# A change to a kernel

A Trainium2 kernel in raw Bass. Each change is traced through the code before it is run; then its result is given, and at the end why.

## The inputs

From the reference program:

~~~python
D_MODEL = 1024
BATCH = 1
SEQ = 512
DEPTH = 2
MLA_HEADS = 8
MLA_Q_LORA = 256
MLA_KV_LORA = 128
MLA_NOPE = 64
MLA_ROPE = 32
MLA_V = 64
MLA_WIDTH = MLA_HEADS * MLA_V
DIFF_HEADS = 4
DIFF_HEAD_DIM = 64
DIFF_WIDTH = DIFF_HEADS * 2 * DIFF_HEAD_DIM
DIFF_ROT = DIFF_HEAD_DIM // 4
ROPE_THETA = 500000.0
Q_BLOCK = 128
DEEPNORM_ALPHA = (2 * DEPTH) ** 0.25
DEEPNORM_BETA = (8 * DEPTH) ** -0.25
LN_EPS = 1e-5
RMS_EPS = 1e-6
IN_SPLITS = (MLA_Q_LORA, MLA_KV_LORA, MLA_ROPE, MLA_WIDTH,
             DIFF_WIDTH, DIFF_WIDTH, DIFF_WIDTH, DIFF_WIDTH, 2 * D_MODEL)
IN_COLS = sum(IN_SPLITS)
SSM_WIDTH = 512
SSM_GROUP = 16
SSM_GROUPS = SSM_WIDTH // SSM_GROUP
SSM_STATE = 64
LOG_DT_MIN = math.log(1e-3)
LOG_DT_MAX = math.log(1e-1)
ATTN_HEADS = 8
HEAD_DIM = 64
ATTN_WIDTH = ATTN_HEADS * HEAD_DIM
D_FF = 2816
FFN_RES = 0.5
N_SUB = 3
IN_WIDTH = SSM_WIDTH + 3 * ATTN_WIDTH + ATTN_HEADS + 2 * D_MODEL
_drawn_inputs = setup_inputs
def setup_inputs(seed=0):
    out = dict(first_inputs(seed))
    for name, value in second_inputs(seed + 1).items():
        if name != "x":
            out[name + "_2"] = value
    return out
def setup_inputs(seed=0):
    import zlib
    import numpy as np
    out = dict(_drawn_inputs(seed))
    spreads = {}
    factors = {'g_q': 8.0,
     'w_q_up': 3.417,
     'g_kv': 8.0,
     'w_kv_up': 3.075,
     'diff_lambda': 2.829,
     'g_diff': 8.0,
     'w_branch_a': 3.06,
     'b_merge': 8.0,
     'mod_b_2': 2.9,
     'norm_pre_2': 4.306,
     'norm_post_2': 5.621,
     'ssm_a_re_2': 200.0,
     'ssm_a_im_2': 65.64,
     'ssm_log_dt_2': 80.832,
     'ssm_b_re_2': 118.52,
     'ssm_b_im_2': 114.736,
     'ssm_c_re_2': 126.632,
     'ssm_c_im_2': 125.856}
    for name, (base, spread) in spreads.items():
        noise = np.random.default_rng([zlib.crc32(name.encode()), seed]).standard_normal(out[name].shape)
        drawn = base * np.exp(spread * noise) if base else spread * noise
        out[name] = __import__('jax').numpy.asarray(drawn.astype(out[name].dtype))
    for name, factor in factors.items():
        out[name] = (out[name] * factor).astype(out[name].dtype)
    return out
~~~

## The kernel

This version passes the check below. Parts that the changes do not touch are left out, as marked.

~~~python
import math
import numpy as np
import concourse.bass as bass
from concourse import mybir
from contextlib import ExitStack
F32 = mybir.dt.float32
F32R = mybir.dt.float32r
ALU = mybir.AluOpType
ACT = mybir.ActivationFunctionType
AX = mybir.AxisListType
P = 128
D = 1024
T = 512
DEPTH = 2
KT = D // P
TT = T // P
HA, QL, KVL, NOPE, ROPE, VH = 8, 256, 128, 64, 32, 64
# ... lines 18 to 26 left out
C_KR = QL + KVL
C_GA = C_KR + ROPE
C_QD = C_GA + AW
C_KD = C_QD + DW
C_VD = C_KD + DW
C_GB = C_VD + DW
C_G = C_GB + DW
RING = 4
BLK = 1024
SW, SG, SN, SP_ = 512, 16, 16, 64
NG = SW // SG
HF = 8
FF = 2816
FT = FF // P
# ... lines 41 to 43 left out
NSUB = 3
# ... lines 45 to 47 left out
class Count:
    def __init__(self, sem):
        self.sem, self.n = sem, 0
    def mark(self, ins):
        ins.then_inc(self.sem, 1)
        self.n = self.n + 1
    def done(self, eng, ins):
        self.mark(ins)
        eng.wait_ge(self.sem, self.n)
# ... lines 57 to 82 left out
        self.hi = [mem(f"w_hi{s}", [P, BLK], F32R) for s in range(RING)]
# ... lines 84 to 86 left out
        self.hi_done, self.lo_done, self.used = sem("w_hi_done"), sem("w_lo_done"), sem("w_used")
# ... lines 88 to 105 left out
    nc.tensor.matmul(out, wl, xh, start=start, stop=False)
    nc.tensor.matmul(out, wh, xl, start=False, stop=False)
    return nc.tensor.matmul(out, wh, xh, start=False, stop=stop)
# ... lines 109 to 111 left out
def values(nc, pe, ring, b0, xh, xl, out, after=None):
# ... lines 113 to 132 left out
        last = nc.tensor.matmul(out[:, t * P:(t + 1) * P], r[:, t:t + 1].broadcast_to([P, P]), ident, start=True, stop=True)
    return last
def first_block(nc, mem, consts, ring, bank, xT, xh, xl, l, w_in, g_q, w_q_up, g_kv, w_kv_up,
                diff_lambda, g_diff, w_branch_a, w_branch_b, b_merge, w_out, ln_gamma, ln_beta,
                lam_dram, c, mod_w, mod_cols):
    ident, rot_a, rot_d, rope_dram, ones, eps = consts
    ctx = ExitStack()
    sems = []
    def sem(name):
        sems.append(ctx.enter_context(nc.semaphore(name)))
        return sems[-1]
    V_GQ, V_GKV, V_GD, V_BM, V_LG, V_LB, V_C, NV = 0, 2, 3, 4, 20, 28, 36, 44
# ... lines 145 to 160 left out
    VA = mem("VA", [P, TT, AW], F32)
    VD = mem("VD", [P, TT, DW], F32)
    QD = mem("QD", [P, HD, T], F32)
    KD = mem("KD", [P, HD, T], F32)
    SG = mem("SG", [P, 2 * TT, T], F32)
# ... lines 166 to 168 left out
    sq = mem("sq", [P, 3, T], F32, over="PTr1")
# ... lines 170 to 194 left out
    acc = mem("acc", [P, T], F32, over="PTr0")
# ... lines 196 to 198 left out
    evac = [sem(f"evacuated{b}") for b in range(8)]
# ... lines 200 to 209 left out
    s_root, s_spread = sem("root_ready"), sem("root_spread")
    s_ctanh, s_mused, s_mturn = sem("c_tanh"), sem("mod_used"), sem("mod_turned")
    s_mload = [sem(f"mod_load{i}") for i in range(len(mraw))]
    s_dve, s_act = sem("dve_step"), sem("act_step")
    B_QD, B_KD, B_UP, B_VD, B_GA, B_GB, B_F = 4, 8, 12, 16, 20, 24, 28
    B_T = B_F + 3 * NG1
    B_BB = B_T + 3
# ... lines 217 to 247 left out
    FIRST_CH = 20
    slot_of = [i % 5 for i in range(FIRST_CH)] + [5 + i % 3 for i in range(24)] + [3 + i % 5 for i in range(28)]
    before = [max((d for d in range(i) if slot_of[d] == slot_of[i]), default=-1) for i in range(NCH)]
    load_at, at = [], 0
    for i in range(NCH):
        first = B_VD + 2 if before[i] < 0 and i < 3 else B_VD + 9 if before[i] < 0 and i < FIRST_CH else B_GB + 8
        if before[i] < 0 and i > FIRST_CH + 3:
            first = B_BB + 9
        at = max(at, first if before[i] < 0 else chunk_at[before[i]] + 9)
# ... lines 257 to 260 left out
    used, turn = [0] * 8, {}
    def hold(label, b):
        turn[label] = (b, used[b])
        used[b] += 1
# ... lines 265 to 270 left out
    for label, b in (("sum_lat", 4), ("rkr", 6), ("root_q", 5), ("root_kv", 7)):
# ... lines 272 to 315 left out
    for i, label in enumerate(order):
# ... lines 317 to 322 left out
    for i, label in enumerate(order):
# ... lines 324 to 326 left out
    for label, b in ((("mod", NGR - 5), 4), (("mod", NGR - 4), 5), (("out", 4), 6), (("mod", NGR - 3), 7), (("out", 5), 4),
                     (("mod", NGR - 2), 5), (("out", 6), 6), (("out", 7), 7), (("mod", NGR - 1), 4), ("mean", 5), ("var", 6)):
        hold(label, b)
    def free(pe, label):
        b, k = turn[label]
        if k:
            pe.wait_ge(evac[b], k)
        return bank[b]
    def held(label):
        return bank[turn[label][0]]
    def read(ins, label):
        return ins.then_inc(evac[turn[label][0]], 1)
    def wait_read(eng, label):
        b, k = turn[label]
        eng.wait_ge(evac[b], k + 1)
# ... lines 342 to 352 left out
    def _(sp):
        def source(n):
            if n < B_UP:
                first = ([0, P, 2 * P, C_KR - NOPE] + [C_QD + m * P for m in range(4)] + [C_KD + m * P for m in range(4)])[n]
# ... lines 357 to 364 left out
            ap, first = {"ga": (w, C_GA), "gb": (w, C_GB), "g1": (w, C_G), "g2": (w, C_G + D),
                         "ba": (wba, 0), "bb": (wbb, 0), "out": (wo, 0)}[kind]
            return ap[:, :, first + m * P:first + (m + 1) * P]
        def modulation(i):
            slot, first = slot_of[i], i // 4 * 512
# ... lines 370 to 406 left out
    def _(pe):
# ... lines 408 to 410 left out
        def product(out, n, s, kt, x, x_lo, wait=None, m=P):
            wh, wl = weights(n, s)
            for k in range(kt):
                if wait is not None:
                    pe.wait_ge(wait, k + 1)
                c = slice(k * P, k * P + m)
                last = mm3(nc, out, wh[:, c], wl[:, c], x[:, k, :], x_lo[:, k, :], k == 0, k == kt - 1)
            return last
# ... lines 419 to 437 left out
        def swap(i, src, rot, rows=slice(0, P)):
# ... lines 439 to 522 left out
        def attend_a(h, k):
# ... lines 524 to 528 left out
            ins = nc.tensor.matmul(out[r, :], VA[:, k, h * VH:(h + 1) * VH], PTr[h % 2][:, k, :],
# ... lines 530 to 550 left out
        def attend_d(h, k):
# ... lines 552 to 555 left out
            ins = nc.tensor.matmul(out[:, :], VD[:, k, h * P:(h + 1) * P], PTr[h % 2][:, k, :],
# ... lines 557 to 620 left out
        for i, label in enumerate(("mean", "var")):
# ... lines 622 to 631 left out
    def _(act):
        def hi(n):
            if n < B_END:
                split_hi(nc, act, ring, n, n // 4, n % 4, width(n))
        def copy(dst, label, src, scale=1.0):
# ... lines 637 to 653 left out
        for q, dst, b0, scale in (("qd", QD, B_QD, DH ** -0.5), ("kd", KD, B_KD, 1.0)):
# ... lines 655 to 703 left out
        def exp_d(j):
            for m in range(2):
                act.wait_ge(s_nm, NA + 2 * j + m + 1)
                act.wait_ge(s_tr, NA + max(j - 1, 0))
                read(nc.scalar.activation(PX[2 * (j % 2) + m][:, :], held(("sd", j, m))[:, :], ACT.Exp,
                                          bias=nmax[:, 1, 2 * j + m:2 * j + m + 1],
# ... lines 710 to 717 left out
        def gate(n):
# ... lines 719 to 722 left out
            if kind in ("g1", "g2"):
# ... lines 724 to 728 left out
                read(nc.scalar.activation((G2 if kind == "g2" else G1)[m][:, :], held((kind, m))[:, :], ACT.Tanh, scale=0.5,
                                          bias=half_b[:, i:i + 1]), (kind, m))
# ... lines 731 to 758 left out
    def _(dve):
        step = Count(s_dve)
        V = nc.vector
# ... lines 762 to 810 left out
        for i, label in enumerate(("root_q", "root_q", "root_kv")):
            wait_read(dve, ("lat", i))
            dve.wait_ge(s_spread, i // 2 + 1)
            ins = V.scalar_tensor_tensor(cT[:, i, :], cT[:, i, :], vcol[:, V_GQ + i:V_GQ + i + 1],
# ... lines 815 to 831 left out
        def chunk(i):
# ... lines 833 to 835 left out
            for k in range(2):
                w = mraw[slot][:, k * 512:(k + 1) * 512]
                cc = cs[:, 2 * (i % 4) + k:2 * (i % 4) + k + 1]
                if i % 4 == k == 0:
                    ins = V.tensor_scalar(macc[:, :], w, cc, None, ALU.mult)
                else:
                    ins = V.scalar_tensor_tensor(macc[:, :], w, cc, macc[:, :], ALU.mult, ALU.add)
# ... lines 843 to 904 left out
        def taken(n):
            kind, m = filler(n)
            if kind == "gb":
                gated(4 + m)
            if kind == "ba":
                dve.wait_ge(ring.used, n + 1)
                wait_read(dve, ("g1", m))
                label = (kind, m)
                read(V.scalar_tensor_tensor(G1[m][:, :], G1[m][:, :], 1.0, held(label)[:, :], ALU.add, ALU.mult), label)
                wait_read(dve, label)
            if kind == "bb":
                dve.wait_ge(ring.used, n + 1)
                wait_read(dve, ("g2", m))
                label = (kind, m)
                a, b = G1[m], G2[m]
                read(V.scalar_tensor_tensor(b[:, :], b[:, :], 1.0, held(label)[:, :], ALU.add, ALU.mult), label)
                wait_read(dve, label)
                step.done(dve, V.tensor_tensor(a[:, :], a[:, :], b[:, :], ALU.add))
                step.done(dve, V.tensor_scalar(MH[m][:, :], a[:, :], 0.5, None, ALU.mult))
                V.scalar_tensor_tensor(ML[m][:, :], a[:, :], 0.5, MH[m][:, :].bitcast(F32), ALU.mult, ALU.subtract).then_inc(s_m, 1)
                dve.wait_ge(s_m, m + 1)
# ... lines 926 to 988 left out
        at = {}
        def scaled(m):
            step.mark(V.tensor_tensor(xT[:, m, :], xT[:, m, :], lstd[:, :], ALU.mult))
            at[m] = step.n
# ... lines 993 to 1001 left out
    first, last = min(x.num for x in sems), max(x.num for x in sems)
# ... lines 1003 to 1015 left out
def second_block(nc, mem, consts, ring, bank, xT, xh, xl, l, mod_b, norm_pre,
                 norm_post, ffn_w_in, ffn_w_out, mix_w_in, forget_b, a_re, a_im, log_dt, b_re, b_im,
                 c_re, c_im, ssm_d, glu_w, attn_w_out, mix_w_out, mod_cols):
    ident, mask, ones, eps, u_dram, y_dram = consts
    ctx = ExitStack()
    sems = []
    def sem(name):
        sems.append(ctx.enter_context(nc.semaphore(name)))
# ... lines 1024 to 1029 left out
    modc = mem("modc", [P, NSUB, 3, KT], F32)
    pre_s = mem("pre_s", [P, NSUB, KT], F32)
    post_s = mem("post_s", [P, NSUB, KT], F32)
    prow = mem("prow", [P, P], F32)
    pcol = mem("pcol", [P, 3, GP], F32)
    ldt = mem("ldt", [P, 2], F32)
    Br, Bi = mem("Br", [P, GP, SG], F32), mem("Bi", [P, GP, SG], F32)
    fw = mem("fw", [P, KT, HF], F32)
# ... lines 1038 to 1044 stand in the diff
    ident_r, mask_r = mem("ident_r", [P, P], F32R, over="vrow2"), mem("mask_r", [P, P], F32R, over="prow")
    pick = mem("pick", [HF, HF], F32R)
    big = mem.at
# ... lines 1048 to 1053 stand in the diff
    Cr, Ci = mem("Cr", [P, GP, 9, SG], F32), mem("Ci", [P, GP, 9, SG], F32)
    Btr, Bti = mem("Btr", [P, GP, P], F32), mem("Bti", [P, GP, P], F32)
    Mt = mem("Mt", [P, NG, P], F32)
    T1r, T1i = mem("T1r", [P, GP, P], F32), mem("T1i", [P, GP, P], F32)
# ... lines 1058 to 1063 left out
    mem.at = big
# ... lines 1065 to 1082 left out
    VT = mem("VT", [P, TT, SW], F32, over="Cr")
    PTr = [mem(f"PT2{i}", [P, TT, T], F32, over="Btr", skip=i * 16 * T) for i in range(2)]
    OA = mem("OA", [P, 4, T], F32, over="Cr", skip=16 * T)
    oh, ol = mem("oh", [P, 4, T], F32R, over="Btr"), mem("ol", [P, 4, T], F32R, over="Bti")
    MH, ML = mem("MH2", [P, KT, T], F32R, over="QT2"), mem("ML2", [P, KT, T], F32R, over="Cr")
    fl = [mem(f"fl{i}", [HF, T], F32, over="acc2", skip=i * 4 * T) for i in range(2)]
    cum = fl[1]
    cum_h, cum_l = mem("cum_h", [HF, T], F32R, over="fl0"), mem("cum_l", [HF, T], F32R, over="fl1")
    nmax, rsum, rinv = (mem(x, [P, 32], F32, over="PWr", skip=128 * i) for i, x in enumerate(("nm2", "rs2", "ri2")))
# ... lines 1092 to 1103 stand in the diff
        turn[label] = (b, used[b])
        used[b] += 1
    def hold_loop(label, banks, times):
        turn[label] = {b: used[b] for b in banks}
        for b in banks:
# ... lines 1109 to 1118 stand in the diff
    for q in ("u", "k", "q"):
        for t in range(4):
            hold((q, t), t)
    hold("f", 4)
# ... lines 1123 to 1135 left out
        hold(("s", j), j % 3)
        hold(("t", j), 3 + j % 2)
        if j % TT == 0:
            hold(("o", j // TT), 5 + j // TT % 2)
# ... lines 1140 to 1150 stand in the diff
            pe.wait_ge(evac[b], k)
        return bank[b]
    def held(label):
        return bank[turn[label][0]]
    def read(ins, label):
        return ins.then_inc(evac[turn[label][0]], 1)
    def wait_read(eng, label):
        b, k = turn[label]
        eng.wait_ge(evac[b], k + 1)
    B_IN = (0, 44 + 32 + 16 + 32 + 8)
    B_OF = (B_IN[0] + 44, B_IN[1] + 44)
    B_U = B_OF[0] + 32
    B_K, B_Q, B_V, B_MG = B_U + 4, B_U + 8, B_U + 12, B_U + 16
    B_MO = B_MG + 32
    B_END = B_OF[1] + 32
    assert B_MO + 8 == B_IN[1]
    CUT = [0, 6, 12, 17, 22]
# ... lines 1168 to 1179 left out
    def _(sp):
        sp.dma_start(prow[0:GP, :], a_re[bass.ds(l, 1)].rearrange("a (g h) p -> (a g) (h p)", h=2)).then_inc(s["params_in"], 16)
        sp.dma_start(prow[GP:2 * GP, :], a_im[bass.ds(l, 1)].rearrange("a (g h) p -> (a g) (h p)", h=2)).then_inc(s["params_in"], 16)
        sp.dma_start(ldt[2 * GP:3 * GP, :], log_dt[bass.ds(l, 1)].rearrange("a (g h) -> (a g) h", h=2)).then_inc(s["params_in"], 16)
        for dst, ap in ((Br, b_re), (Bi, b_im)):
            sp.dma_start(dst[:, :, :], ap[bass.ds(l, 1)].rearrange("a (g h) p n -> (h p) (a g) n", h=2)).then_inc(s["params_in"], 16)
# ... lines 1186 to 1189 left out
        def ffn(sub):
            def hidden(i):
# ... lines 1192 to 1203 left out
        for first in (M_U, M_K, M_Q):
# ... lines 1205 to 1237 left out
    def _(pe):
# ... lines 1239 to 1241 left out
        def product(out, n, b, kt, x, x_lo, wait=None, off=0, k0=0, total=None, at=0):
            wh, wl = weights(n, b)
            total = total or kt
            for k in range(kt):
                if wait is not None:
                    pe.wait_ge(wait, at + k0 + k + 1)
                cc = slice(off + k * P, off + k * P + P)
                last = mm3(nc, out, wh[:, cc], wl[:, cc], x[:, k0 + k, :], x_lo[:, k0 + k, :],
                           k0 + k == 0, k0 + k == total - 1)
            return last
        def products(labels, n0, x, x_lo, at, banks=None):
            banks = banks or [free(pe, label) for label in labels]
            for k in range(KT):
                pe.wait_ge(s["h_split"], at + k + 1)
                for b in range(4):
                    wh, wl = weights(n0 + b, b) if k == 0 else (ring.hi[b], ring.lo[b])
                    cc = slice(k * P, k * P + P)
# ... lines 1259 to 1278 stand in the diff
                    n = i * 4 + (B_IN[sub] + b)
                    product(bank[b], n, b, KT, xh, xl).then_inc(ring.used, 1)
            for b in range(4):
                if turn[f"in{sub}"][b]:
                    pe.wait_ge(evac[b], turn[f"in{sub}"][b])
# ... lines 1284 to 1299 stand in the diff
        products([("u", t) for t in range(4)], B_U, xh, xl, 8)
        pe.wait_ge(s["c_rows"], 64)
        for i, label in enumerate(("crow_r", "crow_i")):
            out = free(pe, label)
            for t in range(4):
                last = nc.tensor.transpose(out[:, t * P:(t + 1) * P], crow[:, i, t, :, :].rearrange("p d c -> p (d c)"), ident[:, :])
            last.then_inc(s["c_turned"], 1)
        for q, b0 in (("k", B_K), ("q", B_Q)):
            for t in range(4):
                product(free(pe, (q, t)), b0 + t, t, KT, xh, xl).then_inc(ring.used, 1)
# ... lines 1310 to 1314 left out
        for i in range(8):
            src = (T1r, T1i)[i // 4]
# ... lines 1317 to 1336 left out
        for part, label in ((Btr, "xr"), (Bti, "xi")):
# ... lines 1338 to 1370 left out
        def attend(h, k):
# ... lines 1372 to 1376 left out
            ins = nc.tensor.matmul(out[r, k * P:T], VT[:, k, h * 64:(h + 1) * 64], PTr[h % 2][:, k, k * P:T],
# ... lines 1378 to 1382 left out
        for j in range(NI):
            if j + 3 < NI:
                scores(j + 3)
            pe.wait_ge(s["probs"], j + 1)
# ... lines 1387 to 1389 left out
            last.then_inc(s["turned"], 1)
# ... lines 1391 to 1394 left out
        with nc.tensor.Fori(0, KT) as i:
            base = turn["merge"]
            for b, (x, x_lo, kt, ready) in enumerate(((xh, xl, KT, None), (xh, xl, KT, None), (zh, zl, 4, "z_split"), (oh, ol, 4, "o_split"))):
                n = i * 4 + (B_MG + b)
                out = b if b < 3 else 4
                pe.wait_ge(evac[out], i + base[out])
                if ready:
                    pe.wait_ge(s[ready], 4)
                last = product(bank[out], n, b, kt, x, x_lo)
                if b == 2:
                    pe.wait_ge(evac[3], i + base[3])
                    last = product(bank[3], n, b, kt, x, x_lo, off=512)
# ... lines 1407 to 1413 stand in the diff
        def hi(n, i=None, step=0):
            if n >= B_END:
                return
            b = n % 4
            if i is None:
                split_hi(nc, act, ring, n, loads(n, b), b, BLK)
# ... lines 1420 to 1441 stand in the diff
            e = 4 * sub
            b_in, b_of, tin, tout = B_IN[sub], B_OF[sub], turn[f"in{sub}"], turn[f"out{sub}"]
            def gates(i):
                for v in range(2):
                    act.wait_ge(ring.used, i * 4 + (b_in + 2 * v + 1))
                    if not isinstance(i, int):
                        act.wait_ge(s["hidden"], i * 2 + FT * sub)
                    nc.scalar.activation(th[v][:, :], bank[2 * v], ACT.Tanh, scale=0.5).then_inc(s["tanh"], 1)
                    for n in (b_in + 4 + 2 * v, b_in + 5 + 2 * v):
                        if isinstance(i, int):
                            hi(n)
                        else:
                            hi(n, i, 4)
# ... lines 1455 to 1473 stand in the diff
        S = small
        act.wait_ge(s["r_ready"], 1)
        nc.scalar.activation(S["tx"][:, :], S["r"][:, :], ACT.Tanh, scale=0.5).then_inc(s["tanh_r"], 1)
        act.wait_ge(s["x_ready"], 1)
        nc.scalar.activation(S["tx"][:, :], S["x"][:, :], ACT.Tanh, scale=0.5).then_inc(s["tanh_x"], 1)
        act.wait_ge(s["angle_ready"], 1)
        nc.scalar.activation(S["s1"][:, :], S["yr"][:, :], ACT.Sin).then_inc(s["sines"], 1)
        nc.scalar.activation(S["sh"][:, :], S["yr"][:, :], ACT.Sin, scale=0.5).then_inc(s["sines"], 1)
# ... lines 1482 to 1488 left out
        for q, dst, b0, scale in (("k", KTr, B_K, 1.0), ("q", QT, B_Q, 64 ** -0.5)):
# ... lines 1490 to 1555 left out
        for j in range(NI):
# ... lines 1557 to 1560 left out
            if q == 0 and h >= 2:
                act.wait_ge(s["attended"], h - 1)
            act.wait_ge(s["turned"], j + 1)
# ... lines 1564 to 1569 left out
        def merge(i):
            for v, b in enumerate((0, 1, 3)):
                act.wait_ge(ring.used, i * 4 + (B_MG + min(b, 2) + 1))
                if not (isinstance(i, int) and i == 0):
                    act.wait_ge(s["merged"], i)
                nc.scalar.activation(PX[v][:, :], bank[b], ACT.Tanh, scale=0.5).then_inc(evac[b], 1)
                for n in ((B_MG + 4 + v,) if v < 2 else (B_MG + 6, B_MG + 7)):
                    if isinstance(i, int):
                        hi(n + 4 * i)
                    else:
                        hi(n, i, 4)
        merge(0)
        with nc.scalar.Fori(1, KT - 1) as i:
            merge(i)
# ... lines 1584 to 1594 stand in the diff
        step = Count(s["dve_step"])
        V, S = nc.vector, small
        def tt(out, a, b, op):
            step.done(dve, V.tensor_tensor(out, a, b, op))
        def ts(out, a, x, op0, y=None, op1=None):
            ins = V.tensor_scalar(out, a, x, None, op0) if op1 is None else V.tensor_scalar(out, a, x, y, op0, op1)
            step.done(dve, ins)
        def stt(out, a, x, b, op0, op1):
            step.done(dve, V.scalar_tensor_tensor(out, a, x, b, op0, op1))
        MUL, ADD, SUB = ALU.mult, ALU.add, ALU.subtract
# ... lines 1605 to 1612 left out
        read(V.tensor_copy(vcol[:, 0:NV], held("vec")[:, 0:NV]), "vec")
        wait_read(dve, "vec")
        flat = modc[:, :, :, :].rearrange("p i j k -> p (i j k)")
        V.tensor_tensor(flat[:, None, :], mod_cols[:, bass.ds(l, 1), :], vcol[:, None, 0:MODC // P], ADD).then_inc(s["modulation"], 1)
# ... lines 1617 to 1669 stand in the diff
                step.n = i * 2 + base
                for v in range(2):
                    t = th[v]
                    dve.wait_ge(s["tanh"], i * 2 + (FT * sub + v + 1))
                    V.scalar_tensor_tensor(t[:, :], t[:, :], 1.0, bank[2 * v], ADD, MUL).then_inc(evac[2 * v], 1)
                    dve.wait_ge(evac[2 * v], i + (tin[2 * v] + 1))
                    dve.wait_ge(ring.used, i * 4 + (B_IN[sub] + 2 * v + 2))
                    V.tensor_tensor(t[:, :], t[:, :], bank[2 * v + 1], MUL).then_inc(evac[2 * v + 1], 1)
                    dve.wait_ge(evac[2 * v + 1], i + (tin[2 * v + 1] + 1))
                    to = bass.ds(i * 2 + v, 1)
                    ts(HH[:, to, :], t[:, None, :], 0.5, MUL)
                    V.scalar_tensor_tensor(HL[:, to, :], t[:, None, :], 0.5, HH[:, to, :].bitcast(F32), MUL, SUB).then_inc(s["hidden"], 1)
            with nc.vector.Fori(0, FT // 2) as i:
                hidden(i)
            step.n = base + FT
            if sub == 0:
                dve.wait_ge(s["params_in"], 16 * 8)
                V.tensor_copy(prow[2 * GP:3 * GP, :].rearrange("g (h p) -> g h p", h=2),
                              ldt[2 * GP:3 * GP, :, None].broadcast_to([GP, 2, SP_])).then_inc(s["dt_spread"], 1)
                split_dve(nc, dve, step, fwh[:, :, :], fwl[:, :, :], fw[:, :, :]).then_inc(s["f_split"], 1)
                tt(dmat[:, :, :], dmat[:, :, :], ident[0:SG, None, 0:SG].broadcast_to([SG, NG, SG]), MUL)
# ... lines 1691 to 1700 stand in the diff
        f = {x: t[:, :] for x, t in S.items()}
        are, aim, ld = (pcol[:, i, :] for i in range(3))
        ts(f["kf"], ld, 1 / LN2, MUL)
        ts(f["kf"], f["kf"], ROUND, ADD)
        ts(f["kf"], f["kf"], -ROUND, ADD)
        stt(f["r"], f["kf"], -LN2_HI, ld, MUL, ADD)
        V.scalar_tensor_tensor(f["r"], f["kf"], -LN2_LO, f["r"], MUL, ADD).then_inc(s["r_ready"], 1)
        ts(f["k"], f["kf"], -127.0, ALU.max, 128.0, ALU.min)
# ... lines 1709 to 1760 left out
        for i, label in enumerate(("crow_r", "crow_i")):
            dve.wait_ge(s["c_turned"], i + 1)
            for h in range(2):
                r = slice(h * SP_, (h + 1) * SP_)
                src = held(label)[r, :].rearrange("p (q h m) -> p q h m", h=2, m=SG)[:, :, h, :]
                ins = V.tensor_copy(ccol[r, i, :, :], src)
# ... lines 1767 to 1882 left out
            V.tensor_scalar(PX[j % 4][:, 0:n], PX[j % 4][:, 0:n], rinv[:, j:j + 1], None, MUL).then_inc(s["probs"], 1)
            gelu(j)
        dve.wait_ge(s["attended"], HF)
        for t in range(4):
            wait_read(dve, ("o", 2 * t))
            wait_read(dve, ("o", 2 * t + 1))
            split_dve(nc, dve, step, oh[:, t, :], ol[:, t, :], OA[:, t, :]).then_inc(s["o_split"], 1)
        dve.wait_ge(s["o_split"], 4)
        base, tb = step.n, turn["merge"]
        with nc.vector.Fori(0, KT) as i:
            step.n = i * 3 + base
            dve.wait_ge(evac[3], i + (tb[3] + 1))
            V.scalar_tensor_tensor(PX[2][:, :], PX[2][:, :], 1.0, bank[2], ADD, MUL).then_inc(evac[2], 1)
            dve.wait_ge(evac[2], i + (tb[2] + 1))
            dve.wait_ge(evac[0], i + (tb[0] + 1))
            stt(PX[2][:, :], PX[0][:, :], 1.0, PX[2][:, :], ADD, MUL)
            dve.wait_ge(evac[1], i + (tb[1] + 1))
            dve.wait_ge(ring.used, i * 4 + (B_MG + 4))
            V.scalar_tensor_tensor(PX[1][:, :], PX[1][:, :], 1.0, bank[4], ADD, MUL).then_inc(evac[4], 1)
            dve.wait_ge(evac[4], i + (tb[4] + 1))
            stt(PX[3][:, :], PX[2][:, :], 0.5, PX[1][:, :], MUL, ADD)
            to = bass.ds(i, 1)
            ts(MH[:, to, :], PX[3][:, None, :], 0.5, MUL)
            V.scalar_tensor_tensor(ML[:, to, :], PX[3][:, None, :], 0.5, MH[:, to, :].bitcast(F32), MUL, SUB).then_inc(s["merged"], 1)
# ... lines 1907 to 1914 stand in the diff
    assert last - first + 1 == len(sems)
    nc.sync.sem_clear(range(first, last + 1))
    nc.all_engine_barrier()
    ctx.close()
class Memory:
    def __init__(self, nc, base, end):
        self.nc, self.at, self.end, self.place = nc, base, end, {}
    def __call__(self, name, shape, dtype, over=None, skip=0):
# ... lines 1923 to 1926 left out
        if over is None:
            at = self.at
            self.at += size
            assert self.at <= self.end, (name, self.at - self.end)
        else:
            at = self.place[over] + skip
        self.place[name] = at
        return self.nc.alloc_sbuf_tensor_at(name, shape, dtype, offset=at)
def program(nc, out, arg):
    big_np, rope_np, lam_np = constants()
    rope_dram = nc.inline_tensor(rope_np, name="rotary")
    big = nc.inline_tensor(big_np, name="tables")
    lam_dram = nc.inline_tensor(lam_np, name="lambda_init")
    ctx = ExitStack()
    with ctx:
        base = (nc.sbuf_base + 31) // 32 * 32
        size = (nc.sbuf_usable_end - base) // 32 * 32 - 64
        ctx.enter_context(nc.sbuf_tensor("arena", [P, size // 4], F32))
        mem = Memory(nc, base, base + size)
        bank = [ctx.enter_context(nc.psum_tensor(f"bank{b}", [P, T], F32))[:, :] for b in range(8)]
        tables = mem("tables_sb", [P, big_np.shape[1]], F32)
        ident, rot_a, rot_d, mask = (tables[:, i * P:(i + 1) * P] for i in range(4))
        ones = mem("ones", [P, 4, P], F32)
        eps = mem("eps", [P, 4], F32)
        ring = Ring(mem, None)
        mod_cols = mem("mod_cols", [P, DEPTH, MODC // P], F32)
        xT = mem("xT", [P, KT, T], F32)
        xh = mem("xh", [P, KT, T], F32R)
        xl = mem("xl", [P, KT, T], F32R)
        u_dram, y_dram = (nc.dram_tensor(x, (SW, T), F32, kind="Internal").ap() for x in ("u_scratch", "y_scratch"))
        start = mem.at
        def turn(out_turned):
# ... lines 1959 to 1981 left out
            def _(pe):
                if not out_turned:
                    pe.wait_ge(s_in, 32)
                for i in range(8):
                    for j in range(4):
                        if out_turned:
                            t, k = i // 2, i % 2 * 4 + j
                            src = xT[:, k, t * P:(t + 1) * P]
                        else:
                            src = rows[:, j, i * P:(i + 1) * P]
# ... lines 1992 to 2005 left out
        mem.at = start
# ... lines 2007 to 2032 left out
~~~

## The check

Each version is built for the chip and then run in the instruction-level simulator with its race detector on. The run must end, and the outputs must be finite and agree with the reference within bounds. A version can fail by a data race, a semaphore race, a deadlock, NaN or inf, wrong values, a read of memory that it has not written, or a refusal by the build. The simulator fills memory that was never written with NaN and refuses most reads of bytes that still belong to an earlier tile.

## Change 1, to the kernel above

~~~diff
--- before.py
+++ after.py
@@ -1038,7 +1038,10 @@
     fwh, fwl = mem("fwh", [P, KT, HF], F32R), mem("fwl", [P, KT, HF], F32R)
     macc = [mem(f"th{i}", [P, T], F32) for i in range(2)]
     sqt = [mem(f"sqt{i}", [P, T], F32) for i in range(2)]
-    acc, rstd = mem("acc2", [P, T], F32), mem("rstd", [P, T], F32)
+    acc, roots = mem("acc2", [P, T], F32), mem("rstd", [P, 4, P], F32)
+    warm = mem("warm", [P, 1], F32)
+    post_r, pre_r = roots[:, 0, :], roots[:, 1, :]
+    ms, ms_t = (mem(x, [P, P], F32, over="tables_sb", skip=4 * P * (1 + i)) for i, x in enumerate(("ms", "ms_t")))
     th = macc
     PX = macc + sqt
     dmat = mem("dmat", [SG, NG, SG], F32)
@@ -1048,6 +1051,8 @@
     HH = mem("HH", [P, FT, T], F32R)
     HL = mem("HL", [P, FT, T], F32R)
     y = mem("y", [P, KT, T], F32, over="xh")
+    ysq = [mem(f"ysq{i}", [P, T], F32, over="xl", skip=4 * T * i) for i in range(2)]
+    ycr = [mem(f"ycr{i}", [P, T], F32, over="xl", skip=4 * T * (2 + i)) for i in range(2)]
     mem.at = big
     QT = mem("QT2", [P, HF // 2, T], F32)
     KTr = mem("KT2", [P, HF // 2, T], F32)
@@ -1092,12 +1097,14 @@
     ring.semaphores(sem)
     evac = [sem(f"evacuated{b}") for b in range(8)]
     names = ("vectors_in", "vectors_turned", "vectors_ready", "c_ready", "modulation", "h_split",
-             "square", "square_taken", "square_added", "mean_ready", "rstd_ready", "tanh", "hidden", "params_in", "dt_spread",
+             "square", "square_taken", "y_square", "y_cross", "sums_taken", "mean_ready", "root_ready", "root_spread",
+             "tanh", "hidden", "params_in", "dt_spread",
              "tanh_r", "tanh_x", "sines", "r_ready", "x_ready", "angle_ready", "c_rows", "c_turned", "c_cols",
              "b_powers", "b_turned", "c_powers", "k_taps", "m_cleared", "m_in", "u_out", "u_in", "injected",
              "phases", "states", "chunk_out", "y_out", "y_in", "y_sum", "gelu_square", "gelu_arg", "gelu_tanh",
              "skip_added", "z_split", "f_split", "f_logits", "f_abs", "f_log", "cum_ready", "scores", "maxima",
-             "probs", "turned", "attended", "o_split", "merged", "dve_step")
+             "probs", "turned", "attended", "o_split", "merged", "dve_step", "tables", "pre_std", "post_ready",
+             "scaled", "new_mean", "h_high")
     s = {x: sem(x) for x in names}
     used, turn = [0] * 8, {}
     def hold(label, b):
@@ -1109,10 +1116,11 @@
             used[b] += times
     hold("vec", 5)
     hold("norm0", 7)
+    hold("pre0", 4)
     hold_loop("in0", range(4), FT // 2)
     hold_loop("out0", range(2), KT // 2)
-    hold("norm1", 7)
-    hold("norm2", 7)
+    for label, b in (("sq0", 7), ("ysq0", 6), ("ycr0", 5), ("post0", 4), ("pre1", 7)):
+        hold(label, b)
     hold("prow", 5)
     hold("crow_r", 5)
     hold("crow_i", 6)
@@ -1140,11 +1148,12 @@
     hold_loop("merge", range(5), KT)
     for m in range(KT):
         hold(("mo", m), m % 4)
-    hold("norm3", 7)
-    hold("norm4", 7)
+    for label, b in (("sq1", 7), ("ysq1", 6), ("ycr1", 5), ("post1", 4), ("pre2", 7)):
+        hold(label, b)
     hold_loop("in1", range(4), FT // 2)
     hold_loop("out1", range(2), KT // 2)
-    hold("norm5", 7)
+    hold("sq2", 7)
+    hold("post2", 4)
     def free(pe, label):
         b, k = turn[label]
         if k:
@@ -1259,20 +1268,41 @@
                     last = mm3(nc, banks[b], wh[:, cc], wl[:, cc], x[:, k, :], x_lo[:, k, :], k == 0, k == KT - 1)
                     if k == KT - 1:
                         last.then_inc(ring.used, 1)
-        def norm(e):
-            if e % 2 == 0:
-                out = free(pe, f"norm{e}")
-                for k in range(KT):
-                    pe.wait_ge(s["square"], 8 * e + k + 1)
-                    nc.tensor.matmul(out, ones[:, 2, :], sqt[k % 2][:, :], start=k == 0, stop=k == KT - 1).then_inc(
-                        s["mean_ready" if k == KT - 1 else "square_taken"], 1)
-                return
-            pe.wait_ge(s["square_added"], 8 * (e // 2) + 8)
-            nc.tensor.matmul(free(pe, f"norm{e}"), ones[:, 2, :], acc[:, :], start=True, stop=True).then_inc(s["mean_ready"], 1)
+        def sums(out, x, start, stop):
+            for g in range(TT):
+                r = slice(32 * g, 32 * g + 32)
+                last = nc.tensor.matmul(out[r, 0:P], ones[:, 2, 0:32], x[:, g * P:(g + 1) * P], start=start, stop=stop)
+            return last
+        def spread_root(n, label, r):
+            out = free(pe, label)
+            pe.wait_ge(s["root_ready"], n)
+            for g in range(TT):
+                one_row = ident[:, 32 * g:32 * g + 1].broadcast_to([P, P])
+                last = nc.tensor.matmul(out[:, g * P:(g + 1) * P], one_row, r, start=True, stop=True)
+            last.then_inc(s["root_spread"], 1)
+        def entry_norm():
+            out = free(pe, "norm0")
+            for k in range(KT):
+                pe.wait_ge(s["square"], k + 1)
+                sums(out, sqt[k % 2], k == 0, k == KT - 1).then_inc(s["mean_ready" if k == KT - 1 else "square_taken"], 1)
+            spread_root(1, "pre0", pre_r)
+        def out_sums(i, m):
+            kinds = [("sq", sqt, s["square"], 8)] + ([("ysq", ysq, s["y_square"], 0), ("ycr", ycr, s["y_cross"], 0)] if i < 2 else [])
+            for label, x, ready, first in kinds:
+                out = free(pe, f"{label}{i}") if m == 0 else held(f"{label}{i}")
+                pe.wait_ge(ready, first + 8 * i + m + 1)
+                last = sums(out, x[m % 2], m == 0, m == KT - 1)
+            last.then_inc(s["mean_ready" if m == KT - 1 else "sums_taken"], 1)
+        def exit_norm(i):
+            out_sums(i, KT - 1)
+            spread_root(2 * i + 2, f"post{i}", post_r)
+            if i < 2:
+                spread_root(2 * i + 3, f"pre{i + 1}", pre_r)
         pe.wait_ge(s["vectors_in"], 48)
         nc.tensor.transpose(held("vec")[:, 0:NV], vrow[0:NV, :], ident[0:NV, 0:NV]).then_inc(s["vectors_turned"], 1)
         def ffn(sub):
-            norm(3 * sub + sub)
+            if sub == 0:
+                entry_norm()
             def hidden(i):
                 for b in range(4):
                     pe.wait_ge(evac[b], i + turn[f"in{sub}"][b])
@@ -1284,16 +1314,17 @@
             products(None, B_IN[sub], xh, xl, 16 * sub, bank[0:4])
             with nc.tensor.Fori(1, FT // 2) as i:
                 hidden(i)
-            with nc.tensor.Fori(0, KT // 2) as i:
-                for v in range(2):
-                    pe.wait_ge(evac[v], i + turn[f"out{sub}"][v])
-                    for b in range(4):
-                        n = i * 8 + (B_OF[sub] + 4 * v + b)
+            for m in range(KT):
+                pe.wait_ge(evac[m % 2], m // 2 + turn[f"out{sub}"][m % 2])
+                for b in range(4):
+                    n = 4 * m + (B_OF[sub] + b)
+                    if m == 0:
                         pe.wait_ge(s["hidden"], FT * sub + CUT[b + 1])
-                        product(bank[v], n, b, CUT[b + 1] - CUT[b], HH, HL, k0=CUT[b], total=FT).then_inc(ring.used, 1)
-            norm(3 * sub + sub + 1)
+                    product(bank[m % 2], n, b, CUT[b + 1] - CUT[b], HH, HL, k0=CUT[b], total=FT).then_inc(ring.used, 1)
+                if m:
+                    out_sums(2 * sub, m - 1)
+            exit_norm(2 * sub)
         ffn(0)
-        norm(2)
         pe.wait_ge(s["dt_spread"], 1)
         out = free(pe, "prow")
         nc.tensor.transpose(out[:, 0:3 * GP], prow[0:3 * GP, :], ident[0:3 * GP, 0:3 * GP]).then_inc(s["vectors_turned"], 1)
@@ -1407,7 +1438,9 @@
                 last.then_inc(ring.used, 1)
         for m in range(KT):
             product(free(pe, ("mo", m)), B_MO + m, m % 4, KT, MH, ML, wait=s["merged"] if m == 0 else None).then_inc(ring.used, 1)
-        norm(3)
+            if m:
+                out_sums(1, m - 1)
+        exit_norm(1)
         ffn(1)
     @block.scalar
     def _(act):
@@ -1420,22 +1453,37 @@
             else:
                 per = step // 4
                 split_hi(nc, act, ring, i * step + n, i * per * (2 if b == 2 and B_MG <= n < B_MG + 32 else 1) + loads(n, b), b, BLK)
-        def square(e, k, src):
-            if k >= 2:
-                if e % 2:
-                    act.wait_ge(s["square_added"], 8 * (e // 2) + k - 1)
-                else:
-                    act.wait_ge(s["square_taken"], 7 * (e // 2) + k - 1)
+        def square(n, k, src):
             nc.scalar.activation(sqt[k % 2][:, :], src, ACT.Square).then_inc(s["square"], 1)
-        def root(e):
-            act.wait_ge(s["mean_ready"], e + 1)
-            read(nc.scalar.activation(rstd[:, :], held(f"norm{e}"), ACT.Sqrt, bias=eps[:, 0:1]), f"norm{e}")
-        def norm_x(e):
+        def sqrt_table():
+            nc.scalar.activation(warm[:, :], eps[:, 0:1], ACT.Sqrt).then_inc(s["tables"], 1)
+        def take_y(i, m, src):
+            if m >= 2:
+                act.wait_ge(s["sums_taken"], 7 * i + m - 1)
+            elif m == 0 and i:
+                act.wait_ge(s["mean_ready"], i + 1)
+            square(8 * i + 8 + m, m, src)
+            if i < 2:
+                nc.scalar.activation(ysq[m % 2][:, :], src, ACT.Square, scale=post_s[:, i, m:m + 1]).then_inc(s["y_square"], 1)
+                act.wait_ge(s["y_cross"], 8 * i + m + 1)
+            return nc.scalar.activation(y[:, m, :], src, ACT.Identity, scale=post_s[:, i, m:m + 1])
+        def root(r, label):
+            read(nc.scalar.activation(r, held(label)[:, 0:P], ACT.Sqrt, bias=eps[:, 0:1]), label)
+        def exit_norm(i):
+            act.wait_ge(s["mean_ready"], i + 2)
+            root(post_r, f"sq{i}")
+            if i < 2:
+                act.wait_ge(s["new_mean"], i + 1)
+                nc.scalar.activation(pre_r, ms[:, :], ACT.Sqrt, bias=eps[:, 0:1]).then_inc(s["pre_std"], 1)
+        def shift(i, k):
+            if k < KT - 1:
+                act.wait_ge(s["scaled"], 7 * i + k + 1)
+            else:
+                wait_read(act, f"pre{i}")
+            nc.scalar.activation(xh[:, k, :], th[k % 2][:, :], ACT.Identity, bias=modc[:, i, 0, k:k + 1]).then_inc(s["h_high"], 1)
+        def shifts(i):
             for k in range(KT):
-                if e:
-                    act.wait_ge(s["y_sum"], 8 * (e // 2 - 1) + k + 1)
-                square(e, k, xT[:, k, :])
-            root(e)
+                shift(i, k)
         for a, ap in ((V_MB, rows(mod_b)), (V_NP, rows(norm_pre)), (V_NQ, rows(norm_post))):
             act.dma_start(vrow[a:a + ap.shape[0], :], ap).then_inc(s["vectors_in"], 16)
         def ffn(sub):
@@ -1455,19 +1503,28 @@
             gates(0)
             with nc.scalar.Fori(1, FT // 2) as i:
                 gates(i)
+            act.wait_ge(s["post_ready"], 1)
             for m in range(KT):
                 n = b_of + 4 * m
-                for b in range(4):
+                for b in range(4 if m < KT - 1 else 3):
                     hi(n + 4 + b)
                 act.wait_ge(ring.used, n + 4)
-                square(e + 1, m, bank[m % 2])
-                nc.scalar.activation(y[:, m, :], bank[m % 2], ACT.Copy).then_inc(evac[m % 2], 1)
-            root(e + 1)
-        norm_x(0)
+                take_y(2 * sub, m, bank[m % 2]).then_inc(evac[m % 2], 1)
+                if m == KT - 2:
+                    sqrt_table()
+            exit_norm(2 * sub)
+            hi(b_of + 4 * KT + 3)
+        for k in range(KT):
+            if k >= 2:
+                act.wait_ge(s["square_taken"], k - 1)
+            square(k, k, xT[:, k, :])
+        act.wait_ge(s["mean_ready"], 1)
+        root(pre_r, "norm0")
         for n in range(4):
             hi(B_IN[0] + n)
+        shifts(0)
         ffn(0)
-        norm_x(2)
+        shifts(1)
         for i, ap in enumerate((c_re, c_im)):
             for d in range(2):
                 act.dma_start(crow[:, i, :, d, :], ap[bass.ds(l, 1)].rearrange("a (t g) m p -> (g m) (a t) p", t=4)).then_inc(s["c_rows"], 16)
@@ -1584,11 +1641,14 @@
         merge(KT - 1)
         for m in range(KT):
             act.wait_ge(ring.used, B_MO + m + 1)
-            square(3, m, held(("mo", m)))
-            read(nc.scalar.activation(y[:, m, :], held(("mo", m)), ACT.Copy), ("mo", m))
-            hi(B_MO + 4 + m)
-        root(3)
-        norm_x(4)
+            read(take_y(1, m, held(("mo", m))), ("mo", m))
+            if m < KT - 1:
+                hi(B_MO + 4 + m)
+            if m == 0:
+                sqrt_table()
+        exit_norm(1)
+        hi(B_MO + 4 + KT - 1)
+        shifts(2)
         ffn(1)
     @block.vector
     def _(dve):
@@ -1617,53 +1677,91 @@
         dve.wait_ge(s["modulation"], 1)
         stt(pre_s[:, :, :], modc[:, :, 1, :], 1.0, vcol[:, V_NP:V_NP + 24].rearrange("p (i k) -> p i k", i=NSUB), ADD, MUL)
         tt(post_s[:, :, :], modc[:, :, 2, :], vcol[:, V_NQ:V_NQ + 24].rearrange("p (i k) -> p i k", i=NSUB), MUL)
-        for i in (0, 2):
-            ts(post_s[:, i, :], post_s[:, i, :], 0.5, MUL)
-        def add_square(e, k):
-            dve.wait_ge(s["square"], 8 * e + k + 1)
-            if k == 0:
-                V.tensor_copy(acc[:, :], sqt[0][:, :]).then_inc(s["square_added"], 1)
-            else:
-                V.tensor_tensor(acc[:, :], acc[:, :], sqt[k % 2][:, :], ADD).then_inc(s["square_added"], 1)
-            dve.wait_ge(s["square_added"], 8 * (e // 2) + k + 1)
-        def root(e):
-            wait_read(dve, f"norm{e}")
-            step.done(dve, V.reciprocal(rstd[:, :], rstd[:, :]))
-        def modulate(i):
-            root(2 * i)
+        ts(post_s[:, 0, :], post_s[:, 0, :], 0.5, MUL)
+        V.tensor_scalar(post_s[:, 2, :], post_s[:, 2, :], 0.5, None, MUL).then_inc(s["post_ready"], 1)
+        def cross(i, m, src):
+            if m >= 2:
+                dve.wait_ge(s["sums_taken"], 7 * i + m - 1)
+            V.scalar_tensor_tensor(ycr[m % 2][:, :], src, post_s[:, i, m:m + 1], xT[:, m, :], MUL, MUL).then_inc(s["y_cross"], 1)
+        def entry_norm():
+            wait_read(dve, "norm0")
+            V.reciprocal(pre_r, pre_r).then_inc(s["root_ready"], 1)
+            step.done(dve, V.tensor_copy(ms[:, :], held("norm0")[:, 0:P]))
+            dve.wait_ge(s["root_spread"], 1)
             at = {}
             def scaled(k):
-                step.mark(V.scalar_tensor_tensor(th[k % 2][:, :], xT[:, k, :], pre_s[:, i, k:k + 1], rstd[:, :], MUL, MUL))
-                at[k] = step.n
-            scaled(0)
-            for k in range(KT):
-                t, shift = th[k % 2], modc[:, i, 0, k:k + 1]
-                dve.wait_ge(step.sem, at[k])
-                step.mark(V.tensor_scalar(xh[:, k, :], t[:, :], shift, None, ADD))
-                high = step.n
-                if k + 1 < KT:
-                    if k:
-                        dve.wait_ge(s["h_split"], 8 * i + k)
-                    scaled(k + 1)
-                dve.wait_ge(step.sem, high)
-                V.scalar_tensor_tensor(xl[:, k, :], t[:, :], shift, xh[:, k, :].bitcast(F32), ADD, SUB).then_inc(s["h_split"], 1)
-            dve.wait_ge(s["h_split"], 8 * i + KT)
-        def add_part(i):
-            root(2 * i + 1)
-            at = {}
-            def scaled(k):
-                step.mark(V.scalar_tensor_tensor(y[:, k, :], y[:, k, :], post_s[:, i, k:k + 1], rstd[:, :], MUL, MUL))
-                at[k] = step.n
+                ins = V.scalar_tensor_tensor(th[k % 2][:, :], xT[:, k, :], pre_s[:, 0, k:k + 1], held("pre0"), MUL, MUL)
+                ins.then_inc(s["scaled"] if k < KT - 1 else evac[turn["pre0"][0]], 1)
             scaled(0)
             for k in range(KT):
                 if k + 1 < KT:
+                    if k:
+                        dve.wait_ge(s["h_split"], k)
                     scaled(k + 1)
-                dve.wait_ge(step.sem, at[k])
+                low(0, k)
+            dve.wait_ge(s["h_split"], KT)
+        def low(i, k):
+            dve.wait_ge(s["h_high"], 8 * i + k + 1)
+            V.scalar_tensor_tensor(xl[:, k, :], th[k % 2][:, :], modc[:, i, 0, k:k + 1], xh[:, k, :].bitcast(F32), ADD, SUB).then_inc(s["h_split"], 1)
+        def exit_norm(i):
+            label, nxt = f"post{i}", f"pre{i + 1}"
+            wait_read(dve, f"sq{i}")
+            V.reciprocal(post_r, post_r).then_inc(s["root_ready"], 1)
+            if i < 2:
+                dve.wait_ge(s["root_ready"], 2 * i + 2)
+                a, b = f"ysq{i}", f"ycr{i}"
+                read(V.tensor_tensor(ms_t[:, :], held(a)[:, 0:P], post_r, MUL), a)
+                wait_read(dve, a)
+                read(V.scalar_tensor_tensor(ms_t[:, :], held(b)[:, 0:P], 2.0, ms_t[:, :], MUL, ADD), b)
+                wait_read(dve, b)
+                tt(ms_t[:, :], ms_t[:, :], post_r, MUL)
+                tt(ms[:, :], ms[:, :], ms_t[:, :], ADD)
+                V.tensor_scalar(ms[:, :], ms[:, :], 0.0, None, ALU.max).then_inc(s["new_mean"], 1)
+                dve.wait_ge(s["pre_std"], i + 1)
+                V.reciprocal(pre_r, pre_r).then_inc(s["root_ready"], 1)
+            dve.wait_ge(s["root_spread"], 2 * i + 2)
+            at = {}
+            def part(k):
+                ins = V.tensor_tensor(y[:, k, :], y[:, k, :], held(label), MUL)
+                if k == KT - 1:
+                    read(ins, label)
+                else:
+                    step.mark(ins)
+                    at[k] = step.n
+            def added(k):
+                if k == KT - 1:
+                    wait_read(dve, label)
+                else:
+                    dve.wait_ge(step.sem, at[k])
                 V.tensor_tensor(xT[:, k, :], xT[:, k, :], y[:, k, :], ADD).then_inc(s["y_sum"], 1)
-            dve.wait_ge(s["y_sum"], 8 * i + KT)
+            def scaled(k):
+                dve.wait_ge(s["y_sum"], 8 * i + k + 1)
+                if k >= 2:
+                    dve.wait_ge(s["h_split"], 8 * i + 8 + k - 1)
+                ins = V.scalar_tensor_tensor(th[k % 2][:, :], xT[:, k, :], pre_s[:, i + 1, k:k + 1], held(nxt), MUL, MUL)
+                ins.then_inc(s["scaled"] if k < KT - 1 else evac[turn[nxt][0]], 1)
+            part(0)
+            if i == 2:
+                for k in range(KT):
+                    if k + 1 < KT:
+                        part(k + 1)
+                    added(k)
+                dve.wait_ge(s["y_sum"], 8 * i + KT)
+                return
+            added(0)
+            dve.wait_ge(s["root_spread"], 2 * i + 3)
+            scaled(0)
+            for k in range(KT):
+                if k + 1 < KT:
+                    part(k + 1)
+                    added(k + 1)
+                    scaled(k + 1)
+                low(i + 1, k)
+            dve.wait_ge(s["h_split"], 8 * i + 16)
         def ffn(sub):
             part = 2 * sub
-            modulate(part)
+            if sub == 0:
+                entry_norm()
             tin = turn[f"in{sub}"]
             base = step.n
             def hidden(i):
@@ -1691,10 +1789,11 @@
                 ts(pick[:, :], ident[0:HF, 0:HF], -1.0, MUL)
                 step.done(dve, V.tensor_copy(ident_r[:, :], ident))
             for m in range(KT):
-                add_square(2 * part + 1, m)
-            add_part(part)
+                if sub == 0:
+                    dve.wait_ge(ring.used, B_OF[0] + 4 * m + 4)
+                    cross(0, m, bank[m % 2])
+            exit_norm(part)
         ffn(0)
-        modulate(1)
         dve.wait_ge(s["vectors_turned"], 2)
         read(V.tensor_copy(pcol[:, :, :].rearrange("p i g -> p (i g)"), held("prow")[:, 0:3 * GP]), "prow")
         wait_read(dve, "prow")
@@ -1907,8 +2006,9 @@
             dve.wait_ge(s["merged"], i + 1)
         step.n = base + 3 * KT
         for m in range(KT):
-            add_square(3, m)
-        add_part(1)
+            dve.wait_ge(ring.used, B_MO + m + 1)
+            cross(1, m, held(("mo", m)))
+        exit_norm(1)
         ffn(1)
     work.close()
     first, last = min(x.num for x in sems), max(x.num for x in sems)
~~~

### Trace

1. Hunks in order.
- Allocations: `rstd` becomes `roots` [P,4,P]; new `warm`; `ms`, `ms_t` over `tables_sb` at bytes 512 and 1024; `ysq`, `ycr` over `xl` slots 0-3.
- Semaphores and holds: new names; banks 7, 6, 5, 4 for sq, ysq, ycr, post; bank 7 for pre1 and pre2, bank 4 for pre0.
- PE: `sums`, `spread_root`, `out_sums`; the out loop of the FFN is unrolled; `mo` products interleave sums.
- ACT: `take_y`, two square roots, `shift` writes `xh`.
- DVE: `cross`, `low`, the mean-square update, a fused exit and entry norm.

2. Algebra and shapes. `sums` writes `out[r, 0:P]` with `r` = 32g..32g+31, from a [128,32] stationary slice and tokens 128g..128g+127. Each of the four outputs starts at 0/32/64/96, which the Trainium skill's TensorE page lists as legal column positions. Does `start` of one g clear another's sum? The PSUM page makes the zero region bank × quadrant, and each g owns one quadrant, so the sums survive. All 128 partitions are written before `root` reads `[:, 0:P]`. `spread_root` uses column 32g of `ident` broadcast, so out[m,t] = r[32g,t]: token order is restored.

3. Does the new mean square match the next input? `ysq` holds (post·y)², `ycr` holds y·post·x. DVE forms (ysq·r + 2·ycr)·r and adds it to `ms`, which is mean((x + post·y·r)²). The clamp at 0 guards rounding. `post_s` carries the 0.5 for sub-blocks 0 and 2 in `y`, and for sub-block 0 also in the sums of `ysq` and `ycr`. The same `ones[:, 2, ...]` weight serves all the sums.

4. Counts. `square`: entry 1..8, then 8+8i+m+1; i=2, m=7 waits 32, and 8+24 are made. `sums_taken`: 7 per i; `take_y(1,2)` waits 8, which is `out_sums(1,0)`; buffer 0 is then free. `mean_ready`: entry 1, then i+2. `root_ready` and `root_spread`: 1; 2,3; 4,5; 6, matching 2i+2 and 2i+3. `scaled`: 7 per norm; `shift(1,0)` waits 8. `h_high` and `h_split`: 8 per norm, and PE still waits at 0, 8, 16. `y_cross`: 8i+m+1 up to 16. Each counter is incremented by one engine.

5. Bank counters. Bank 7: norm0 (0), sq0 (1), pre1 (2); `free("pre1")` waits 2, which ACT's `root(post_r, "sq0")` makes. Then DVE's `scaled(7)` makes 3, which `wait_read(act, "pre1")` needs. Bank 4: pre0, then post0 waits for one count, made by entry `scaled(7)`. Bank 5: vec, ycr0, prow. Out banks 0 and 1 take one increment per m, four each, agreeing with `hold_loop("out0", range(2), KT // 2)`.

6. Can the interleaving deadlock? PE runs product 0, product 1, sums 0, product 2. Product 2 needs evac[0] from `take_y(0)`, which needs only `y_cross` 1. `take_y(2)` needs sums 0, already issued. At m=7 PE runs product 7, sums 6, then `out_sums(0,7)`, which needs ACT's m=7 squares and DVE's cross. ACT defers `hi(b_of + 4*KT + 3)` past the norm; that block is `B_U+3`, first used after the norm. For `mo`, the deferred `B_MO + 4 + KT - 1` is the last of the next `B_IN[1]` group. No cycle results.

7. Aliasing of `y` and `xh`. ACT's `shift(i+1,k)` writes `xh[:,k]`, the bytes of `y[:,k]`. Could DVE still read them? `scaled(k)` first waits `y_sum` 8i+k+1, then increments what ACT waits on, so `added(k)` has finished. Slots 0-3 of `xl` hold `ysq`/`ycr`: PE has read them before `mean_ready`, and `low` comes after `root_spread`. On the way in, `take_y` and `cross` wait for `ring.used` of the out product, queued after every `xl` read on PE, whose matmuls complete in order.

8. `th` reuse. For k=2 in the exit norm, `scaled(2)` waits `h_split` 8i+8+1, that is `low(0)`, which itself waited for `shift(0)` through `h_high`. Both readers of `th[0]` are done. The last trip, `scaled(7)`, waits for `low(5)`, issued in trip k=5. The loop order `part, added, scaled, low` leaves no wait on a later instruction.

9. `ms` over the tables. `ident` is bytes 0-511, rot_a 512-1023, rot_d 1024-1535, mask from 1536. `ms` and `ms_t` fill exactly rot_a and rot_d. Would a later first block read destroyed tables? `mod_cols` is [P, DEPTH, ...] and allocated outside, with layer `l` read by the second block, which suits all first blocks running before the second ones. An alternating order would break this, but the driving loop is left out. The mask is untouched. `ms` itself is written by `entry_norm` before any read.

10. Scalars and small buffers. ACT reads `post_s` after `post_ready`; the earlier writes were waited by `stt`, `tt`, `ts`. `modc` reaches ACT through `scaled`. `pre_r` is rewritten by ACT after `new_mean`, which follows DVE's wait on the previous `root_spread`; `post_r` is rewritten after `mean_ready`, later on PE than its spread. `warm` is written from `eps` only, and nothing reads it.

11. One PSUM question: ACT's `square(...)` and DVE's `cross(0, m, bank[m % 2])` both start on `ring.used` and read the same bank. Does anything order them? `act.wait_ge(s["y_cross"], ...)` stands after the two squares, so it orders only the final Identity, and ensures that evac covers DVE's read. The two read streams overlap. The PSUM page says that even read against read on one bank × quadrant raises `PSUM_COLLISION` on silicon. No bytes are changed by either, so a data-race check on conflicting accesses sees no pair; whether the simulator models read-read collisions is not shown. This remains open.

12. Operand rules. `cross` has one PSUM tensor and `xT` in SBUF; `part` and `scaled` also take one PSUM tensor each; the `ms_t` operations likewise. ACT writes F32R into `xh` as `split_hi` writes the ring. `warm` is the only growth of the arena, a few bytes. About nine semaphores are added net.

13. Weighing. Counters, buffers and algebra close. The riskiest access is the simultaneous ACT and DVE read of the out bank in step 11, closed against overwriting by the `y_cross` wait before the evac increment but not against a strict bank rule; second is `ms` over the rotary tables. The forecast is a pass, with a bank conflict as the likeliest failure.

Verdict before the run: it passes the check (chance of passing: 69 in 100).

### Result

The version failed with a data race.

~~~text
PsumBankConflict: PSUM bank conflict (core 0): Activation READ(bank0) and the earlier DVE READ(bank0) both use PSUM bank 0, partitions 0-31, and nothing orders them: the earlier instruction is DVE instruction #1305 and engine Activation is only synchronized with DVE instructions through #1298.
Prior Instruction I-11196 : DVE TensorScalarPtr wait:S[w_used]>=48 out=[dt.float32@ycr0_5950_set:[[512, 128], [1, 512]]] in=[dt.float32@bank0_set:[[512, 128], [1, 512]], dt.float32@post_s_5923_set:[[24, 128], [1, 1]], dt.float32@xT_65_set:[[4096, 128], [1, 512]]] op0=AluOpType.mult reverse0=False op1=AluOpType.mult reverse1=False apply_transpose=False is_tensor_scalar_addr=False is_scalar_tensor_tensor=True is_tensor_tensor_scan=False negate_second_output=False  update:S[y_cross]++1
Current Instruction I-10170 : ACT Activation wait:S[w_used]>=48 out=[dt.float32@sqt0_5934_set:[[512, 128], [1, 512]]] in=[dt.float32@bank0_set:[[512, 128], [1, 512]], 0, 1, 0] func=ActivationFunctionType.Square  update:S[square]++1
~~~

## Trying a fix

Step 11 found it: the earlier DVE instruction is `cross(0, m, bank[m % 2])` into `ycr0`, the current ACT one the `Square` into `sqt0`. Both wait for `w_used` 48 alone. A repair must put `take_y`'s `y_cross` wait before its first bank read, which also covers `("mo", m)`.

~~~diff
--- before.py
+++ after.py
@@ -1463,8 +1463,9 @@
             elif m == 0 and i:
                 act.wait_ge(s["mean_ready"], i + 1)
+            if i < 2:
+                act.wait_ge(s["y_cross"], 8 * i + m + 1)
             square(8 * i + 8 + m, m, src)
             if i < 2:
                 nc.scalar.activation(ysq[m % 2][:, :], src, ACT.Square, scale=post_s[:, i, m:m + 1]).then_inc(s["y_square"], 1)
-                act.wait_ge(s["y_cross"], 8 * i + m + 1)
             return nc.scalar.activation(y[:, m, :], src, ACT.Identity, scale=post_s[:, i, m:m + 1])
         def root(r, label):
~~~

Every ACT read of an output bank now follows the DVE read, and the later evac increment still covers both. No count changes. `cross(i, m)` needs only the product and, from m = 2, the sums of m - 2, whose squares ACT has already issued, so no cycle forms. What may still surface is a fault the first one hid, above all `ms` over the rotary tables, whose driving loop is left out, or another bank pair. Chance of passing: 77 in 100.

The patched version passed the check.

The run confirms that the patched version passes the check; it was not run on a chip. The patch cures the fault: DVE reads the bank first, then ACT, in both output loops. It gives up only the overlap of ACT's two squares with `cross`. "Every ACT read of an output bank now follows the DVE read" does not hold for `ffn(1)`: `if i < 2` skips the wait there, and DVE has no `cross`, so that loop has no pair to order. The word "must" in the try is too strong as well: `cross` could instead wait for ACT's `y_square`, with ACT's wait for `y_cross` left before the Identity. The feared fault in `ms` did not show.

## Why change 1 failed

The rule is the one that the Trainium skill's PSUM page gives: two engines may not use one bank and quadrant at the same time, reads included. A wait shared by both readers says when each may start, and orders neither against the other.

In the output loops before the change ACT alone read these banks, with `square(e + 1, m, bank[m % 2])` and the Copy; DVE's `add_square` read `sqt` in SBUF.

The hazard is real on a chip too: with overlapping streams, the page's measurements have a ScalarE read with a VectorE read raising `PSUM_COLLISION` on 20 of 20 executes, and colliding readers mostly get wrong data. This kernel was not run on one.

The trace in hindsight. Step 11 found the exact pair and failed to conclude. It quoted the rule that read against read collides, then said "No bytes are changed by either, so a data-race check on conflicting accesses sees no pair" and left the matter open. That assumed a checker which looks only at changed bytes. The result files the PSUM bank conflict under a data race, and the page that the step cites includes reads against reads.

The printed code decides it: no semaphore stood between the two first reads, so the pair was unordered on every schedule. Step 13 then ranked an established fault as a mere risk and forecast a pass.

A comparison with the kernel before the change would have shown the new reader. The deciding counts in steps 4, 5 and 6 hold, and so does the finding of step 6 that the interleaving has no cycle; the patched version moves one wait and ends its run.

To carry over. When a change lets a second engine read or write a PSUM bank and quadrant that another engine uses, find the semaphore that orders the two accesses; a shared start condition, or a wait placed after the first access, does not order them.
